# Normalisation factors: reciprocal square root on the Scalar engine with a shorter Newton correction on the Vector engine, in the helpers shared by all four norms

A Trainium2 kernel in raw Bass, reviewed for correctness before it was run.

## The reference

~~~python
import jax, jax.numpy as jnp
from jax import lax
import numpy as np
D_MODEL = 2048
BATCH = 1
SEQ = 256
DEPTH = 1
DEC_BATCH = 8
DEC_SEQ = 1
PAST_LEN = 256
PAGE_SIZE = 128
N_META = 16
SB_HEADS = 16
SB_HEAD_DIM = 64
D_ATTN = SB_HEADS * SB_HEAD_DIM
SB_SCALE = SB_HEAD_DIM ** -0.5
SB_BIAS_INIT = -7.0
Q_BLOCK = 128
D_CONV = D_MODEL // 2
CONV_WIDTH = 31
PEER_HEADS = 8
PEER_N_KEYS = 128
PEER_N_EXPERTS = PEER_N_KEYS * PEER_N_KEYS
PEER_QUERY_DIM = 256
PEER_HALF = PEER_QUERY_DIM // 2
PEER_TOPK = 16
PEER_TOKEN_CHUNK = 128
IN_COLS = 3 * D_ATTN + 2 * D_CONV + 2 * D_MODEL
SPLITS = (D_ATTN, 2 * D_ATTN, 3 * D_ATTN, 3 * D_ATTN + 2 * D_CONV, 3 * D_ATTN + 2 * D_CONV + D_MODEL)
RMS_EPS = 1e-6
LN_EPS = 1e-5
kernel_name = "hybrid_stickbreak_conformer_peer_step"
def rmsnorm(x, g):
    xf = x.astype(jnp.float32)
    y = xf * lax.rsqrt(jnp.mean(xf * xf, axis=-1, keepdims=True) + RMS_EPS)
    return (y * g.astype(jnp.float32)).astype(x.dtype)
def layernorm(x, g, b):
    xf = x.astype(jnp.float32)
    mu = jnp.mean(xf, axis=-1, keepdims=True)
    var = jnp.mean(jnp.square(xf - mu), axis=-1, keepdims=True)
    y = (xf - mu) * lax.rsqrt(var + LN_EPS)
    return (y * g.astype(jnp.float32) + b.astype(jnp.float32)).astype(x.dtype)
def split_projection(h, w_in):
    bsz, t = h.shape[0], h.shape[1]
    proj = jnp.einsum('btd,dc->btc', h, w_in)
    q, k, v, glu_in, gate_a, gate_c = jnp.split(proj, SPLITS, axis=-1)
    conv_in = glu_in[..., :D_CONV] * jax.nn.sigmoid(glu_in[..., D_CONV:])
    def heads(z):
        return z.reshape(bsz, t, SB_HEADS, SB_HEAD_DIM)
    return heads(q), heads(k), heads(v), conv_in, gate_a, gate_c
def stick_breaking(q, k, v, bias, q_pos, k_pos):
    z = jnp.einsum('bqhd,bshd->bhqs', q, k).astype(jnp.float32) * SB_SCALE
    z = z + bias.astype(jnp.float32)[None, :, None, None]
    visible = (k_pos[None, :] < q_pos[:, None])[None, None]
    log_1m = jnp.where(visible, jax.nn.log_sigmoid(-z), 0.0)
    tail = lax.cumsum(log_1m, axis=3, reverse=True) - log_1m
    a = jnp.where(visible, jnp.exp(jax.nn.log_sigmoid(z) + tail), 0.0)
    o = jnp.einsum('bhqs,bshd->bqhd', a.astype(v.dtype), v)
    return o.reshape(o.shape[0], o.shape[1], D_ATTN)
def sb_prompt(q, k, v, bias):
    bsz, t = q.shape[0], q.shape[1]
    n_blocks = (t - N_META) // Q_BLOCK
    key_pos = jnp.arange(t, dtype=jnp.int32)
    meta_pos = jnp.arange(N_META, dtype=jnp.int32)
    meta_out = stick_breaking(q[:, :N_META], k[:, :N_META], v[:, :N_META], bias, meta_pos, meta_pos)
    def block(b):
        start = N_META + b * Q_BLOCK
        qb = lax.dynamic_slice_in_dim(q, start, Q_BLOCK, axis=1)
        return stick_breaking(qb, k, v, bias, start + jnp.arange(Q_BLOCK, dtype=jnp.int32), key_pos)
    blocks = lax.map(block, jnp.arange(n_blocks, dtype=jnp.int32))
    real = jnp.moveaxis(blocks, 0, 1).reshape(bsz, n_blocks * Q_BLOCK, D_ATTN)
    return jnp.concatenate([meta_out, real], axis=1)
def conv_branch(padded, w_dw, b_dw, ln_g, ln_b):
    y = lax.conv_general_dilated(padded, w_dw[:, None, :], window_strides=(1,), padding='VALID',
                                 dimension_numbers=('NWC', 'WIO', 'NWC'), feature_group_count=D_CONV)
    y = y + b_dw
    return jax.nn.silu(layernorm(y, ln_g, ln_b))
def peer_ffn(h, w_query, sub_keys, expert_u, expert_v):
    shape = h.shape
    flat = h.reshape(-1, shape[-1])
    n = flat.shape[0]
    n_chunks = -(-n // PEER_TOKEN_CHUNK)
    flat = jnp.pad(flat, ((0, n_chunks * PEER_TOKEN_CHUNK - n), (0, 0)))
    def chunk(hc):
        qry = (hc @ w_query).reshape(-1, PEER_HEADS, 2, PEER_HALF)
        s = jnp.einsum('chpk,pnk->chpn', qry, sub_keys).astype(jnp.float32)
        s1, i1 = lax.top_k(s[:, :, 0], PEER_TOPK)
        s2, i2 = lax.top_k(s[:, :, 1], PEER_TOPK)
        cand_s = (s1[..., :, None] + s2[..., None, :]).reshape(-1, PEER_HEADS, PEER_TOPK * PEER_TOPK)
        cand_i = (i1[..., :, None] * PEER_N_KEYS + i2[..., None, :]).reshape(-1, PEER_HEADS, PEER_TOPK * PEER_TOPK)
        top_s, pos = lax.top_k(cand_s, PEER_TOPK)
        idx = jnp.take_along_axis(cand_i, pos, axis=-1)
        gate = jax.nn.softmax(top_s, axis=-1).astype(hc.dtype)
        act = jax.nn.gelu(jnp.einsum('cd,chkd->chk', hc, expert_u[idx]))
        return jnp.einsum('chk,chkd->cd', gate * act, expert_v[idx])
    out = lax.map(chunk, flat.reshape(n_chunks, PEER_TOKEN_CHUNK, shape[-1]))
    return out.reshape(-1, shape[-1])[:n].reshape(shape)
def layer_tail(x, attn, conv_act, gate_a, gate_c, w_pa, w_pc, w_o, g_ffn, w_query, sub_keys, expert_u, expert_v):
    branch_a = jnp.einsum('bta,ad->btd', attn, w_pa)
    branch_c = jnp.einsum('btc,cd->btd', conv_act, w_pc)
    mixed = jax.nn.sigmoid(gate_a) * branch_a + jax.nn.sigmoid(gate_c) * branch_c
    x = x + jnp.einsum('btd,de->bte', mixed, w_o)
    return x + peer_ffn(rmsnorm(x, g_ffn), w_query, sub_keys, expert_u, expert_v)
def setup_inputs(seed: int = 0) -> dict:
    key = jax.random.key(seed)
    ks = jax.random.split(key, 24)
    n_pages = PAST_LEN // PAGE_SIZE
    n_used = DEC_BATCH * n_pages
    n_pool = n_used + (n_used + 3) // 4
    f32 = jnp.float32
    def nrm(k, shape, scale):
        return jax.random.normal(k, shape, f32) * scale
    page_table = jax.random.permutation(ks[0], n_pool)[:n_used].reshape(DEC_BATCH, n_pages).astype(jnp.int32)
    return {
        'x_prompt': nrm(ks[1], (BATCH, SEQ, D_MODEL), 1.0),
        'x_sample': nrm(ks[2], (DEC_BATCH, DEC_SEQ, D_MODEL), 1.0),
        'cache_k': nrm(ks[3], (DEPTH, n_pool, PAGE_SIZE, SB_HEADS, SB_HEAD_DIM), 1.0),
        'cache_v': nrm(ks[4], (DEPTH, n_pool, PAGE_SIZE, SB_HEADS, SB_HEAD_DIM), 1.0),
        'state_conv': nrm(ks[5], (DEPTH, DEC_BATCH, CONV_WIDTH - 1, D_CONV), 0.5),
        'page_table': page_table,
        'meta_tokens': nrm(ks[6], (N_META, D_MODEL), 1.0),
        'norm_mix_g': 1.0 + nrm(ks[7], (DEPTH, D_MODEL), 0.02),
        'w_in': nrm(ks[8], (DEPTH, D_MODEL, IN_COLS), D_MODEL ** -0.5),
        'sb_bias': SB_BIAS_INIT + nrm(ks[22], (DEPTH, SB_HEADS), 0.1),
        'w_dw': nrm(ks[9], (DEPTH, CONV_WIDTH, D_CONV), CONV_WIDTH ** -0.5),
        'b_dw': nrm(ks[10], (DEPTH, D_CONV), 0.02),
        'conv_ln_g': 1.0 + nrm(ks[11], (DEPTH, D_CONV), 0.02),
        'conv_ln_b': nrm(ks[12], (DEPTH, D_CONV), 0.02),
        'w_branch_attn': nrm(ks[13], (DEPTH, D_ATTN, D_MODEL), D_ATTN ** -0.5),
        'w_branch_conv': nrm(ks[14], (DEPTH, D_CONV, D_MODEL), D_CONV ** -0.5),
        'w_out': nrm(ks[15], (DEPTH, D_MODEL, D_MODEL), D_MODEL ** -0.5),
        'norm_ffn_g': 1.0 + nrm(ks[16], (DEPTH, D_MODEL), 0.02),
        'w_query': nrm(ks[17], (DEPTH, D_MODEL, PEER_HEADS * PEER_QUERY_DIM), D_MODEL ** -0.5),
        'sub_keys': nrm(ks[18], (DEPTH, 2, PEER_N_KEYS, PEER_HALF), PEER_HALF ** -0.5),
        'expert_u': nrm(ks[19], (DEPTH, PEER_N_EXPERTS, D_MODEL), D_MODEL ** -0.5),
        'expert_v': nrm(ks[20], (DEPTH, PEER_N_EXPERTS, D_MODEL), 0.5 * PEER_HEADS ** -0.5),
        'norm_final_g': 1.0 + nrm(ks[21], (D_MODEL,), 0.02),
    }
def reference(x_prompt, x_sample, cache_k, cache_v, state_conv, page_table, meta_tokens, norm_mix_g, w_in,
              sb_bias, w_dw, b_dw, conv_ln_g, conv_ln_b, w_branch_attn, w_branch_conv, w_out, norm_ffn_g, w_query,
              sub_keys, expert_u, expert_v, norm_final_g):
    bsz = x_prompt.shape[0]
    dec_b, dec_s = x_sample.shape[0], x_sample.shape[1]
    past_len = page_table.shape[1] * cache_k.shape[2]
    meta = jnp.broadcast_to(meta_tokens[None].astype(x_prompt.dtype), (bsz, N_META, D_MODEL))
    xp = jnp.concatenate([meta, x_prompt], axis=1)
    xs = x_sample
    q_pos_s = past_len + jnp.arange(dec_s, dtype=jnp.int32)
    k_pos_s = jnp.arange(past_len + dec_s, dtype=jnp.int32)
    k_p_list, v_p_list, c_p_list, k_s_list, v_s_list, c_s_list = [], [], [], [], [], []
    for l in range(DEPTH):
        h = rmsnorm(xp, norm_mix_g[l])
        q, k, v, conv_in, gate_a, gate_c = split_projection(h, w_in[l])
        attn = sb_prompt(q, k, v, sb_bias[l])
        padded = jnp.concatenate([jnp.zeros((bsz, CONV_WIDTH - 1, D_CONV), conv_in.dtype), conv_in], axis=1)
        conv_act = conv_branch(padded, w_dw[l], b_dw[l], conv_ln_g[l], conv_ln_b[l])
        xp = layer_tail(xp, attn, conv_act, gate_a, gate_c, w_branch_attn[l], w_branch_conv[l], w_out[l],
                        norm_ffn_g[l], w_query[l], sub_keys[l], expert_u[l], expert_v[l])
        k_p_list.append(k)
        v_p_list.append(v)
        c_p_list.append(padded[:, -(CONV_WIDTH - 1):])
        hs = rmsnorm(xs, norm_mix_g[l])
        q_s, k_s, v_s, conv_in_s, gate_a_s, gate_c_s = split_projection(hs, w_in[l])
        k_past = cache_k[l][page_table].reshape(dec_b, past_len, SB_HEADS, SB_HEAD_DIM)
        v_past = cache_v[l][page_table].reshape(dec_b, past_len, SB_HEADS, SB_HEAD_DIM)
        k_all = jnp.concatenate([k_past, k_s], axis=1)
        v_all = jnp.concatenate([v_past, v_s], axis=1)
        attn_s = stick_breaking(q_s, k_all, v_all, sb_bias[l], q_pos_s, k_pos_s)
        padded_s = jnp.concatenate([state_conv[l].astype(conv_in_s.dtype), conv_in_s], axis=1)
        conv_act_s = conv_branch(padded_s, w_dw[l], b_dw[l], conv_ln_g[l], conv_ln_b[l])
        xs = layer_tail(xs, attn_s, conv_act_s, gate_a_s, gate_c_s, w_branch_attn[l], w_branch_conv[l], w_out[l],
                        norm_ffn_g[l], w_query[l], sub_keys[l], expert_u[l], expert_v[l])
        k_s_list.append(k_s)
        v_s_list.append(v_s)
        c_s_list.append(padded_s[:, -(CONV_WIDTH - 1):])
    y_prompt = rmsnorm(xp, norm_final_g)[:, N_META:]
    y_sample = rmsnorm(xs, norm_final_g)
    k_prompt = jnp.stack(k_p_list)
    v_prompt = jnp.stack(v_p_list)
    conv_prompt = jnp.stack(c_p_list)
    k_sample = jnp.stack(k_s_list)
    v_sample = jnp.stack(v_s_list)
    conv_sample = jnp.stack(c_s_list)
    return (y_prompt, y_sample, k_prompt, v_prompt, conv_prompt, k_sample, v_sample, conv_sample)
_drawn_inputs = setup_inputs
def setup_inputs(seed=0):
    import zlib
    import numpy as np
    out = dict(_drawn_inputs(seed))
    spreads = {}
    factors = {'cache_k': 3.058,
     'cache_v': 2.873,
     'sb_bias': 8.0,
     'b_dw': 3.749,
     'conv_ln_g': 4.952,
     'conv_ln_b': 5.439,
     'w_branch_attn': 2.854,
     'norm_ffn_g': 4.301,
     'norm_final_g': 2.759}
    for name, (base, spread) in spreads.items():
        noise = np.random.default_rng([zlib.crc32(name.encode()), seed]).standard_normal(out[name].shape)
        drawn = base * np.exp(spread * noise) if base else spread * noise
        out[name] = __import__('jax').numpy.asarray(drawn.astype(out[name].dtype))
    for name, factor in factors.items():
        out[name] = (out[name] * factor).astype(out[name].dtype)
    return out
~~~

## The kernel before

This version passed the check below.

Parts that the change does not touch are left out, as marked.

~~~python
from contextlib import ExitStack
import concourse.bass as bass
from concourse import mybir
F32 = mybir.dt.float32
F32R = mybir.dt.float32r
U32 = mybir.dt.uint32
I32 = mybir.dt.int32
ACT = mybir.ActivationFunctionType
ALU = mybir.AluOpType
AX_X = mybir.AxisListType.X
P = 128
D = 2048
KD = D // P
SEQ, DEC, META = 256, 8, 16
LIVE = SEQ + DEC
NT = LIVE + META
HEADS, HD = 16, 64
DA = HEADS * HD
KA = DA // P
DC = 1024
KC = DC // P
TAPS = 31
PAGES = 2
PH, PK = 8, 16
NK = 128
RMS_EPS, LN_EPS = 1e-6, 1e-5
HALF = 8
QT = HALF // 2
RAW, SPLIT = 4, 4
AHEAD = 3
T_IN, T_BR, T_OUT, T_QRY = 72, 16, 16, 16
PAIR_ATT = 24
PAIR_Q, PAIR_V, PAIR_GLU, PAIR_IN = 4, 12, 20, T_IN // 2
PAIR_BR = PAIR_IN + T_BR // 2
PAIR_OUT = PAIR_BR + T_OUT // 2
PAIR_QRY = PAIR_OUT + T_QRY // 2
PAIR_U = PAIR_QRY + NK // 2
HEAD_SPLITS = 28
DEC_PAIRS = 3
SPARE_TILE = 80
GROUPS = (16, 32)
TG = sum(GROUPS)
TD = LIVE - TG
TT, RT = 3, 2
NEG_BIG = -3.0e38
MASKED = -1.0e30
# ... lines 47 to 54 left out
def program(nc, ctx, weights, xT, gains, u_tiles, expert_v, v_rows, cache_k, cache_v, stateT, page_table, sb_bias,
# ... lines 56 to 71 left out
    gain = place("gain", at["iota"], [P, 3, KD])
    bias = place("bias", at["gain"], [P, HEADS])
    eps = place("eps", at["bias"], [P, 2])
    pages = place("pages", at["eps"], [P, DEC * PAGES], I32)
    page_f = place("page_f", at["pages"], [P, DEC * PAGES])
    part = place("part", at["page_f"], [P, 2])
# ... lines 78 to 90 left out
    gch = place("gch", at["sums"], [P, 3, TG])
    gw = place("gw", at["gch"], [P, TG])
    gu = place("gu", at["gw"], [P, TG])
    same = place("same", at["gu"], [P, TG])
    poff = place("poff", at["same"], [P, 3])
    assert at["poff"] <= early
    X = 38400
# ... lines 98 to 100 left out
    Y = X + 33792
# ... lines 102 to 109 left out
    Z = at["tmp"]
    h = [place("h_hi", Z, [P, KD, NT], F32R), place("h_lo", Z + 17920, [P, KD, NT], F32R)]
    PADC = TAPS - 1
# ... lines 113 to 127 left out
    GH = 4
    ZW, ZM = GH * 384, 256
# ... lines 130 to 155 left out
    QK = at["attn"]
# ... lines 157 to 163 left out
    rstd2 = place("rstd2", at["acc2"], [P, LIVE])
    root2 = place("root2", at["rstd2"], [P, LIVE])
    tmp2 = place("tmp2", at["root2"], [P, LIVE])
    raw2 = [place("raw2_hi", QK, [P, KD, LIVE], F32R), place("raw2_lo", QK + 16896, [P, KD, LIVE], F32R)]
    W = place("W", Y, [P, NK, TD])
# ... lines 169 to 196 left out
    SPARE_PAIR = spare // TD // 2
# ... lines 198 to 213 left out
    ps = ctx.enter_context(nc.psum_tensor("ps", [P, 8, 512], F32))
    u_dram = nc.dram_tensor("u_spill", [NK, P, TG], F32, kind="Internal").ap()
    u_rows = u_dram.rearrange("n p (t o) -> (n p t) o", o=1)
    w_dram = nc.dram_tensor("w_spill", [NK, P, TD], F32, kind="Internal").ap()
    w_cells = w_dram.rearrange("n p (t o) -> (n p t) o", o=1)
    g_dram = nc.dram_tensor("g_spill", [TG, 3, PH * PK], F32, kind="Internal").ap()
    q_dram = nc.dram_tensor("q_spill", [DEC, DA], F32, kind="Internal").ap()
    x2_dram = nc.dram_tensor("x2_spill", [P, KD, LIVE], F32, kind="Internal").ap()
    def sem(name):
        return ctx.enter_context(nc.semaphore(name))
# ... lines 224 to 228 left out
    steps = {"vec": 0, "act": 0}
    def vchain(ins):
        steps["vec"] += 1
        ins.then_inc(vec_step, 1)
    def vwait(dve):
        dve.wait_ge(vec_step, steps["vec"])
    a_halves = weights
# ... lines 236 to 245 left out
        act.wait_ge(mm_done, q0 + k + 1)
        nc.scalar.copy(hi[k % SPLIT][:], raw_quarter(k)).then_inc(hi_done, 1)
    def split_lo(dve, q0, k):
        dve.wait_ge(hi_done, q0 + k + 2 * RAW + 1)
        dve.wait_ge(mm_done, q0 + k + 1)
        nc.vector.tensor_tensor(lo[k % SPLIT][:], raw_quarter(k), hi[k % SPLIT][:].bitcast(F32),
                                ALU.subtract).then_inc(lo_done, 1)
    def tile_done(eng, i, b):
        eng.wait_ge(mm_done, 8 * i + 4 * b + 4 + SPLIT)
    def quarter_products(pe, q0, k, out, rhs, first, n, start, stop):
        pe.wait_ge(hi_done, q0 + k + 2 * RAW + 1)
        for j in range(QT):
            a = hi[k % SPLIT][:, j]
            pe.matmul(out, a, rhs[0][:, first + j, 0:n], start=start and j == 0, stop=False)
            pe.matmul(out, a, rhs[1][:, first + j, 0:n], start=False, stop=False)
        pe.wait_ge(lo_done, q0 + k + 2 * RAW + 1)
        for j in range(QT):
            m = pe.matmul(out, lo[k % SPLIT][:, j], rhs[0][:, first + j, 0:n], start=False,
                          stop=stop and j == QT - 1)
        m.then_inc(mm_done, 1)
    def pe_tile(pe, i, b, rhs, n, bank=None):
        for r in range(4):
            quarter_products(pe, 8 * i, 4 * b + r, ps[:, b if bank is None else bank, 0:n], rhs, QT * r, n,
                             r == 0, r == 3)
    def pe_pairs(pe, first, last, rhs, n):
        with pe.Fori(first, last) as i:
            for b in range(2):
                pe.wait_ge(tile_free[b], i + 1)
                pe_tile(pe, i, b, rhs, n)
    def four(split, eng, i, b):
        for k in range(4 * b + AHEAD, 4 * b + AHEAD + 4):
            split(eng, 8 * i, k)
    def act_pairs(act, first, last, even, odd):
        with act.Fori(first, last) as i:
            for b, read in ((0, even), (1, odd)):
                four(split_hi, act, i, b)
                if read:
                    tile_done(act, i, b)
                    read(i)
    sq_ready, sq_used, sum_ready, root_ready = sem("sq_ready"), sem("sq_used"), sem("sum_ready"), sem("root_ready")
    norm_ready, norm_hi, norm_lo = sem("norm_ready"), sem("norm_hi"), sem("norm_lo")
    CALL = (None, 0, KC, KC + KD)
    CALL_N = KD
    def pool_sum(pool, total, slots, j, call, n):
        pool.wait_ge(sq_ready, call + j + 1)
        if j >= 2:
            pool.wait_ge(sq_used, call + j)
        nc.gpsimd.tensor_tensor(total[:, 0:n], slots[:, 0, 0:n] if j == 1 else total[:, 0:n], slots[:, j % 4, 0:n],
                                ALU.add).then_inc(sq_used, 2 if j == 1 else 1)
    def pe_sum(pe, total, call, tiles, n):
        pe.wait_ge(sq_used, call + tiles)
        pe.matmul(ps[:, 7, 0:n], ones[:], total[:, 0:n], start=True, stop=True).then_inc(sum_ready, 1)
    def act_root(act, rt, nth, dim, e, n, at_bank=7):
        act.wait_ge(sum_ready, nth)
        nc.scalar.activation(rt[:, 0:n], ps[:, at_bank, 0:n], ACT.Sqrt, bias=eps[:, e:e + 1],
                             scale=1.0 / dim).then_inc(root_ready, 1)
    def dve_rstd(dve, n, rt, rs, tp, nth, dim, e, at_bank=7):
        dve.wait_ge(root_ready, nth)
        vchain(nc.vector.reciprocal(rs[:, 0:n], rt[:, 0:n]))
        vchain(nc.vector.tensor_scalar(tp[:, 0:n], ps[:, at_bank, 0:n], 1.0 / dim, eps[:, e:e + 1], ALU.mult, ALU.add))
        vwait(dve)
        vchain(nc.vector.scalar_tensor_tensor(out=rt[:, 0:n], in0=rs[:, 0:n], scalar=-0.5, in1=rs[:, 0:n],
                                              op0=ALU.mult, op1=ALU.mult))
        vwait(dve)
        vchain(nc.vector.tensor_tensor(rt[:, 0:n], rt[:, 0:n], tp[:, 0:n], ALU.mult))
        vwait(dve)
        vchain(nc.vector.scalar_tensor_tensor(out=rs[:, 0:n], in0=rt[:, 0:n], scalar=1.5, in1=rs[:, 0:n],
                                              op0=ALU.add, op1=ALU.mult))
        vwait(dve)
    def norm_scaled(src, slots, s, j, g, rs, n):
        nc.vector.scalar_tensor_tensor(out=slots[:, s, 0:n], in0=src[:, j, 0:n],
                                       scalar=gain[:, g, j:j + 1] if isinstance(j, int) else gain[:, g, bass.ds(j, 1)],
                                       in1=rs[:, 0:n], op0=ALU.mult, op1=ALU.mult).then_inc(norm_ready, 1)
    def norm_hi_part(act, parts, slots, s, j, count, n):
        act.wait_ge(norm_ready, count + 1)
        nc.scalar.copy(parts[0][:, j, 0:n], slots[:, s, 0:n]).then_inc(norm_hi, 1)
    def norm_lo_part(dve, parts, slots, s, j, count, n):
        dve.wait_ge(norm_hi, count + 1)
        nc.vector.tensor_tensor(parts[1][:, j, 0:n], slots[:, s, 0:n], parts[0][:, j, 0:n].bitcast(F32),
                                ALU.subtract).then_inc(norm_lo, 1)
    def pe_tile_follow(pe, i, b, rhs, n, ready, count):
        for r in range(4):
            pe.wait_ge(ready, count + QT * (r + 1))
            quarter_products(pe, 8 * i, 4 * b + r, ps[:, b, 0:n], rhs, QT * r, n, r == 0, r == 3)
    zeros_made, w_zeroed = sem("zeros_made"), sem("w_zeroed")
    x_in = [sem(f"x_in{c}") for c in range(4)]
    gain_in, vec_in, const_ready = sem("gain_in"), sem("vec_in"), sem("const_ready")
    raw_h_hi, raw_h_lo = sem("raw_h_hi"), sem("raw_h_lo")
    fill0, glu_done = sem("fill0"), sem("glu_done")
    x_sq_dve = sem("x_sq_dve")
    x_sq, x_sum, st_free, st_new = sem("x_sq"), sem("x_sum"), sem("st_free"), sem("st_new")
    rows_ready, part_ready, out_done, kv_done = sem("rows_ready"), sem("part_ready"), sem("out_done"), sem("kv_done")
    conv_done, tap_done = sem("conv_done"), sem("tap_done")
    page_in = [sem(f"page_in{s}") for s in range(4)]
    page_used, zd_done, q_tr, q8_done = sem("page_used"), sem("zd_done"), sem("q_tr"), sem("q8_done")
    q_out_dram, pick_done, epad_zero = sem("q_out_dram"), sem("pick_done"), sem("epad_zero")
    qb_in = [sem("qb_in0"), sem("qb_in1")]
    vm_ready, dec_out = sem("vm_ready"), sem("dec_out")
    d_act, d_vec, d_pe, d_vec2 = sem("d_act"), sem("d_vec"), sem("d_pe"), sem("d_vec2")
    bd_made, bd_ready, at_hi, at_lo = sem("bd_made"), sem("bd_ready"), sem("at_hi"), sem("at_lo")
    vt_ready, vn_ready, z_ready, zm_ready = sem("vt_ready"), sem("vn_ready"), sem("z_ready"), sem("zm_ready")
    last_ready = sem("last_ready")
    z_kept, z_masked, abs_done, e_done = sem("z_kept"), sem("z_masked"), sem("abs_done"), sem("e_done")
    sp_parts = sem("sp_parts")
    ln_done, sp_ready, t_ready, tm_ready = sem("ln_done"), sem("sp_ready"), sem("t_ready"), sem("tm_ready")
    t_added, a_ready, o_ready, o_done = sem("t_added"), sem("a_ready"), sem("o_ready"), sem("o_done")
    act_go, pe_go, dve_go = sem("act_go"), sem("pe_go"), sem("dve_go")
    NG = HEADS // GH
    NP = DEC * PAGES
    NORM_AT = [1, 2, 3, 4, 5, 7, 8, 9, 10, 11, 13, 14, 15, 16, 17, 18]
    LATER = 3
    def norm_at(step):
        return NORM_AT.index(step) if step in NORM_AT else None
    GATE_TILES = 2 * (PAIR_IN - PAIR_GLU)
    ZERO_N = 2 * NK // GATE_TILES
    PAIR_K = PAIR_Q + 1
    PAIR_SOFT = PAIR_K + DEC
    PAIR_PAGES = PAIR_SOFT + 2
    Z_AFTER = [-1, 7, 15, 23]
    T_AFTER = [4, 12, 20, 28]
    O_AFTER = [6, 14, 22, 30]
    EARLY = 5
# ... lines 368 to 382 left out
    TAPS_DONE = len(tap_at)
    tap_at.update({t: TAPS_DONE + n for n, t in enumerate(rest)})
    TAPS_LEFT = len(rest)
    TAPS_IN = 3 * [7, 6, 6, 4, 4, 4, 6, 7] + [8, 8, 7, 5, 4, 4, 6, 2]
    STATE_AT = [1, 4, 6, 9, 12, 14, 17, 20]
    assert sum(TAPS_IN) >= TAPS_LEFT and len(STATE_AT) == KC
    ZCOLS = [slice(0, (ZW + ZM) // 2), slice((ZW + ZM) // 2, ZW + ZM)]
# ... lines 390 to 402 left out
    with nc.Block() as block:
        @block.sync
        def _(sp):
# ... lines 406 to 413 left out
            for n in range(4, 2 * RAW):
                first_quarter(n)
            for t, src in ((dw, w_dwT), (cvec, conv_vecs), (bias, sb_bias), (pages, page_table)):
                sp.dma_start(t[:], src).then_inc(vec_in, 16)
            sp.dma_start(st[:, 0:KC * DEC * PADC], stateT.rearrange("p j b t -> p (j b t)")).then_inc(vec_in, 16)
# ... lines 419 to 435 left out
        def _(pool):
            pool.sem_inc(tile_free[0], 1)
            pool.sem_inc(tile_free[1], 1)
            nc.gpsimd.memset(ones[:], 1.0).then_inc(fill0, 1)
            nc.gpsimd.memset(eps[:, 0:1], RMS_EPS).then_inc(fill0, 1)
            nc.gpsimd.memset(eps[:, 1:2], LN_EPS).then_inc(fill0, 1)
            nc.gpsimd.memset(zeros[:], 0.0).then_inc(zeros_made, 1)
            nc.gpsimd.memset(ident[:], 0.0).then_inc(const_ready, 1)
# ... lines 444 to 521 left out
        def _(act):
            act.sem_inc(hi_done, 2 * RAW)
            act.wait_ge(fill0, 3)
            nc.scalar.activation(root[:, 0:2], eps[:], ACT.Copy, scale=1.0)
            act.wait_ge(gain_in, 16)
            def x_square(j):
# ... lines 528 to 559 left out
            def keep_z(g):
                act.wait_ge(z_ready, 2 * (g + 1))
                for i in (0, 2, 1, 3):
                    nc.scalar.activation(main_of(z, i), main_bank(i), ACT.Identity,
                                         bias=bias[:, GH * g + i:GH * g + i + 1]).then_inc(z_kept, 1)
                act.wait_ge(last_ready, 2 * (g + 1))
                for i in (0, 2, 1, 3):
                    nc.scalar.activation(last_of(z, i), last_bank(i), ACT.Identity,
                                         bias=bias[:, GH * g + i:GH * g + i + 1]).then_inc(z_kept, 1)
            def abs_z(g):
                act.wait_ge(z_masked, 3 * (g + 1))
# ... lines 571 to 574 left out
            def ln_z(g):
                act.wait_ge(e_done, g + 1)
                nc.scalar.activation(e[:], e[:], ACT.Ln, bias=1.0).then_inc(ln_done, 1)
            def exp_t(g):
                act.wait_ge(t_added, 2 * (g + 1))
# ... lines 580 to 594 left out
            for i in range(PAIR_V, PAIR_GLU):
# ... lines 596 to 602 left out
                for r in range(4):
# ... lines 604 to 607 left out
                    if i == PAIR_SOFT and r == 2:
                        act.wait_ge(d_act, 2)
                        nc.scalar.activation(ed[:], ed[:], ACT.Ln, bias=1.0).then_inc(d_act, 1)
                    if i == PAIR_PAGES and r == 0:
                        act.wait_ge(epad_zero, 1)
# ... lines 613 to 671 left out
        def _(pe):
# ... lines 673 to 680 left out
            for r in range(4):
                quarter_products(pe, 8, r, ps[:, 2, 0:LIVE], h2, QT * r, LIVE, r == 0, r == 3)
                if r == LATER - 1:
                    pe.wait_ge(x_sum, 3)
                    for j in range(QT):
                        m = pe.matmul(ps[:, 7, 0:NT], ones[:], sqs[:, j, :], start=j == 0, stop=j == QT - 1)
                    m.then_inc(sum_ready, 1)
            pe_tile(pe, 1, 1, h2, LIVE, 3)
            pe_pairs(pe, 2, PAIR_Q, h2, LIVE)
# ... lines 690 to 819 left out
        def _(dve):
# ... lines 821 to 875 left out
            dve.wait_ge(part_ready, 1)
            vchain(nc.vector.tensor_copy(page_f[:], pages[:]))
            vwait(dve)
            nc.vector.tensor_scalar(rows[:], page_f[:], float(P), part[:, 0:1], ALU.mult,
                                    ALU.add).then_inc(rows_ready, 1)
# ... lines 881 to 938 left out
            for i in range(PAIR_K, PAIR_GLU):
                b = i - PAIR_K
                for k in range(8):
# ... lines 942 to 947 left out
                    if i == PAIR_SOFT and k == 2:
                        dve.wait_ge(zd_done, NP)
                        vchain(nc.vector.tensor_tensor(zd[:], zd[:], spread(spread(bias[:], 1, PAGES), 1, DEC),
                                                       ALU.add))
                        vwait(dve)
                        nc.vector.tensor_scalar(sd[:], zd[:], 0.0, None, ALU.max).then_inc(d_vec, 1)
                    if i == PAIR_SOFT + 1 and k == 0:
# ... lines 955 to 957 left out
                    if i == PAIR_SOFT + 1 and k == 4:
# ... lines 959 to 962 left out
                        nc.vector.tensor_copy(tri16_r[:], tri16[:])
                        vchain(nc.vector.tensor_tensor(bm4[:], bias[0:GH * META].rearrange("p (g i) -> p g i", i=GH),
                                                       spread(m16[:], 1, NG), ALU.mult))
                        vwait(dve)
                        vchain(nc.vector.tensor_reduce(bm[:], bm4[:], AX_X, ALU.add))
                    if i == PAIR_PAGES and k == 1:
                        dve.wait_ge(d_pe, 1)
# ... lines 970 to 975 left out
                    if i > PAIR_V:
                        for j, tp in tap_order[i - 1 - PAIR_V][2 * k:2 * k + 2]:
                            early_tap(j, tp)
                if i >= PAIR_V:
                    glu_out(i - PAIR_V)
# ... lines 981 to 988 left out
            def state_conv(js):
                for j in js:
                    old = st[:, DEC * PADC * j:DEC * PADC * (j + 1)].rearrange("p (b t) -> p b t", t=PADC)
                    vchain(nc.vector.tensor_tensor(stp[:], old, spread(dw[:, j, 0:PADC], 1, DEC), ALU.mult))
                    vwait(dve)
                    vchain(nc.vector.tensor_reduce(yc[:, j, SEQ:LIVE], stp[:], AX_X, ALU.add))
                    vwait(dve)
            def state_newest():
                dve.sem_inc(st_free, 1)
                for j in range(KC):
                    vchain(nc.vector.scalar_tensor_tensor(out=yc[:, j, SEQ:LIVE], in0=stn[:, j, :],
                                                          scalar=dw[:, j, PADC:TAPS], in1=yc[:, j, SEQ:LIVE],
                                                          op0=ALU.mult, op1=ALU.add))
                vwait(dve)
                vchain(nc.vector.tensor_tensor(yc[:, :, SEQ:LIVE], yc[:, :, SEQ:LIVE], spread(cvec[:, 0, :], 2, DEC),
                                               ALU.add))
            def keep_values(g):
# ... lines 1006 to 1110 left out
    PAIR_CV = PAIR_IN + 4
    SIG = 4
# ... lines 1113 to 1128 left out
    def mid_gpsimd(pool):
# ... lines 1130 to 1135 left out
        for j in range(1, KC):
            pool_sum(pool, acc2, work2, j, CALL[1], LIVE)
        pool.wait_ge(sum_ready, 2)
        nc.gpsimd.memset(acc2[:], 0.0).then_inc(acc_zero, 1)
        pool.wait_ge(acc_zero, 1)
        with pool.Fori(0, KD // 2) as i:
            for b in range(2):
                pool.wait_ge(sq_ready, CALL[2] + 2 * i + b + 1)
                pool.wait_ge(sq_used, CALL[2] + 2 * i + b)
                pool.sem_inc(pool_go, 1)
                nc.gpsimd.tensor_tensor(acc2[:], acc2[:], work2[:, b, :], ALU.add).then_inc(sq_used, 1)
    def mid_scalar(act):
        def sigmoid(q):
            t = slice(SIG * q, SIG * (q + 1))
            nc.scalar.activation(gates[:, t, :], gates[:, t, :], ACT.Sigmoid).then_inc(sig_done, 1)
        sigmoid(0)
        for m in range(32):
            split_hi(act, 8 * (PAIR_IN + m // 8), m % 8 + AHEAD)
            if m in (0, 1):
                sigmoid(1 + m)
            if 4 <= m < 8:
                for j in (2 * (m - 4), 2 * (m - 4) + 1):
                    act.wait_ge(cen_done, j + 1)
                    if j >= 4:
                        act.wait_ge(sq_used, CALL[1] + j - 3)
                    nc.scalar.square(work2[:, j % 4, :], yc[:, j, :]).then_inc(sq_ready, 1)
            if m == 12:
                act_root(act, root2, 2, DC, 1, LIVE)
            if 13 <= m < 18:
                sigmoid(3 + m - 13)
            if 18 <= m < 22:
                for j in (2 * (m - 18), 2 * (m - 18) + 1):
                    act.wait_ge(nrm_done, j + 1)
                    nc.scalar.activation(yc[:, j, :], yc[:, j, :], ACT.Silu, bias=cvec[:, 2, j:j + 1],
                                         scale=cvec[:, 1, j:j + 1]).then_inc(silu_done, 1)
            if m in (23, 25):
                js = slice(KC // 2 * ((m - 23) // 2), KC // 2 * ((m - 23) // 2 + 1))
                act.wait_ge(silu_done, KC)
                nc.scalar.copy(cv_p[0][:, js], yc[:, js]).then_inc(cv_hi, 1)
        with act.Fori(PAIR_CV, PAIR_BR) as i:
            for b in range(2):
                four(split_hi, act, i, b)
                n = 2 * (i - PAIR_CV) + b
                act.wait_ge(mixed_done, n + 1)
                nc.scalar.copy(mx[0][:, bass.ds(2 * n, 2), :], gates[:, bass.ds(2 * n, 2), :]).then_inc(mx_hi, 1)
        with act.Fori(PAIR_BR, PAIR_OUT) as i:
            for b in range(2):
                four(split_hi, act, i, b)
                t = 2 * (i - PAIR_BR) + b
                act.wait_ge(x2_done, t + 1)
                act.sem_inc(act_go, 1)
                nc.scalar.activation(raw2[0][:, t, :], x[:, t, 0:LIVE], ACT.Copy, scale=gain[:, 1, bass.ds(t, 1)])\
                    .then_inc(raw2_hi, 1)
                act.wait_ge(sq_used, CALL[2] + t - 1)
                act.sem_inc(act_go, 1)
                nc.scalar.square(work2[:, b, :], x[:, t, 0:LIVE]).then_inc(sq_ready, 1)
        nc.scalar.activation(root2[:, 0:2], eps[:], ACT.Sqrt)
        four(split_hi, act, PAIR_OUT, 0)
        split_hi(act, 8 * PAIR_OUT, 4 + AHEAD)
        act_root(act, root2, 3, D, 0, LIVE)
        for k in range(1, 4):
            split_hi(act, 8 * PAIR_OUT, 4 + AHEAD + k)
            if k < 3:
                norm_hi_part(act, h2, work2, k - 1, k - 1, CALL_N + k - 1, LIVE)
        with act.Fori(PAIR_OUT + 1, PAIR_QRY) as i:
            for b in range(2):
                j = 2 * (i - PAIR_OUT) + b
                for k in range(4):
                    split_hi(act, 8 * i, 4 * b + AHEAD + k)
                    if k == 0:
                        norm_hi_part(act, h2, work2, b, j, CALL_N + j, LIVE)
    def mid_tensor(pe):
        def branch_tile(i, b, rhs):
            for r in range(4):
                quarter_products(pe, 8 * i, 4 * b + r, ps[:, 2 * b + r // 2, 0:LIVE], rhs,
                                 QT * (r % 2), LIVE, r % 2 == 0, r % 2 == 1)
        for n in range(8):
            i, b = PAIR_IN + n // 2, n % 2
            pe.wait_ge(tile_free[b], i + 1)
            if n == 0:
                pe.wait_ge(at_lo, 2)
                branch_tile(i, b, at_p)
                pe.wait_ge(mean_step, KC - 1)
                pe.matmul(ps[:, 6, 0:LIVE], ones[:], acc2[:], start=True, stop=True).then_inc(mu_ready, 1)
            else:
                branch_tile(i, b, at_p)
            if n == 2:
                pe_sum(pe, acc2, CALL[1], KC, LIVE)
        pe.wait_ge(cv_lo, 2)
        with pe.Fori(PAIR_CV, PAIR_BR) as i:
            for b in range(2):
                pe.wait_ge(tile_free[b], i + 1)
                branch_tile(i, b, cv_p)
        pe.wait_ge(tile_free[0], PAIR_BR + 1)
        pe_tile_follow(pe, PAIR_BR, 0, mx, LIVE, mx_lo, 0)
        pe.wait_ge(tile_free[1], PAIR_BR + 1)
        pe_tile(pe, PAIR_BR, 1, mx, LIVE)
        pe_pairs(pe, PAIR_BR + 1, PAIR_OUT, mx, LIVE)
        def scores(i, b):
            pe.wait_ge(tile_free[b], i + 2)
            pe.wait_ge(sc_done, 2 * (i - PAIR_OUT) + b + 1)
            for t in range(RT):
                m = pe.matmul(ps[:, 2 + b, P * t:P * t + P], qry[:, b, P * t:P * t + P], skT[:, b, :],
                              start=True, stop=True)
            m.then_inc(sc_ready, 1)
        pe.wait_ge(sk_in, 16)
        pe.wait_ge(tile_free[0], PAIR_OUT + 1)
        pe_tile_follow(pe, PAIR_OUT, 0, raw2, LIVE, raw2_lo, 0)
        pe_sum(pe, acc2, CALL[2], KD, LIVE)
        def query_tile(i, b, at=3):
            pe.wait_ge(tile_free[b], i + 1)
# ... lines 1247 to 1266 left out
    def mid_vector(dve):
        for m in range(32):
# ... lines 1269 to 1277 left out
            if m == 13:
                dve_rstd(dve, LIVE, root2, rstd2, tmp2, 2, DC, 1)
            if 14 <= m < 18:
                for j in (2 * (m - 14), 2 * (m - 14) + 1):
# ... lines 1282 to 1342 left out
        split_lo(dve, 8 * PAIR_OUT, 4 + AHEAD)
        dve_rstd(dve, LIVE, root2, rstd2, tmp2, 3, D, 0)
        query_out(PAIR_OUT, 0)
        for k in range(1, 4):
# ... lines 1347 to 1381 left out
    PAIR_H = PAIR_QRY + DEC_PAIRS
    PAIR_R = PAIR_H + PH * HEAD_SPLITS // 8
    BATCH = 1
    BATCHES = PH // BATCH
    PAIR_S = [PAIR_H + HEAD_SPLITS * BATCH * (b + 1) // 8 for b in range(BATCHES)]
    SOFT = 5
    CELLS = 16 * PH * PK
    CHUNKS = NK // 4
    PAIR_W = PAIR_U - 10
    UP_CHUNKS = 3 * (PAIR_U - 1 - PAIR_W) + 1
    DROWS = PH * DEC
    rows_zero = sem("rows_zero")
    SEL = 16 * (2 + 2 * PH)
    C0 = 4 * PAIR_U
    LATE = NK // 8 - 4
    FIRST = 4
    LATE_ADDS = [(0, 2, 4, 6), (0, 2, 4, 6), (0, 2, 4, 6), (0, 2, 3, 4)]
    assert CHUNKS - UP_CHUNKS == FIRST and 4 * (LATE - FIRST + 4) == TG and 3 * (NK // 8) == TG and GROUPS == (16, 32)
    SECOND = FIRST + GROUPS[0] // 4
    G_FIRST = [sum(GROUPS[:g]) for g in range(len(GROUPS))]
    def group_of(j):
        return max(g for g in range(len(GROUPS)) if j >= G_FIRST[g])
    THREE = 4 * (LATE - FIRST)
# ... lines 1405 to 1588 left out
                nc.gpsimd.memset(gacc[:], 0.0).then_inc(gacc_zero, 1)
    def experts_scalar(act):
        def gelu(i, b):
            n = 2 * (i - PAIR_QRY) + b
            nc.scalar.activation(W[:, bass.ds(n, 1), :], ps[:, b:b + 1, 0:TD], ACT.Gelu_apprx_tanh)
            act.wait_ge(u_out[b], 16 * (i - PAIR_QRY) + 1)
            act.sem_inc(act_go, 1)
            nc.scalar.activation(ust[b][:], ps[:, b, TD:LIVE], ACT.Gelu_apprx_tanh).then_inc(tile_free[b], 1)
        def w_part(c, p, i, k):
            if p == 0:
                act.wait_ge(w_mul, CHUNKS + 3 if isinstance(i, int) and i else UP_CHUNKS + 3)
            act.wait_ge(mm_done, 2 * C0 + 2 * c)
            nc.scalar.copy(whl[k // 2 % 2][:, :, 0], W[:, chunk(i, k), :]).then_inc(whi_done, 2)
        def exp_weights(b):
            act.wait_ge(soft, SOFT * b + 2)
            w = chosen[:, 2, 0:TT if b == 0 else RT, BATCH * b:BATCH * b + BATCH]
            nc.scalar.activation(w, w, ACT.Exp).then_inc(soft_act, 1)
        def up_pair(i, after):
            for k in range(8):
                split_hi(act, 8 * i, AHEAD + k)
                after(k)
                if k % 4 == 3:
                    tile_done(act, i, k // 4)
                    gelu(i, k // 4)
        def up_pairs(first, last):
            act_pairs(act, first, last, lambda i: gelu(i, 0), lambda i: gelu(i, 1))
        act.wait_ge(spill_done, 16)
        up_pair(PAIR_QRY, lambda k: None)
        ends = [PAIR_QRY] + PAIR_S
        for b in range(BATCHES):
            up_pairs(ends[b] + 1, ends[b + 1])
            up_pair(ends[b + 1], lambda k: exp_weights(b) if k == HEAD_SPLITS * (b + 1) % 8 + 2 else None)
        up_pairs(PAIR_R + 1, PAIR_R + 5)
        act.wait_ge(sel_out, SEL)
        up_pairs(PAIR_R + 5, PAIR_U - 1)
        up_pair(PAIR_U - 1, lambda k: w_part(0, 0, 0, 0) if k == 7 else None)
        def after_pass(p):
            if p == 0:
                for n, m in enumerate((1, 0, 3, 2)):
                    act.wait_ge(mm_done, 2 * C0 + 2 * NK + SPLIT - 1 + n // 2)
                    if n % 2:
                        act.wait_ge(acc_hi, m + 1)
                    nc.scalar.copy(half_sum[:, 2 * m:2 * m + 2, :],
                                   ps[:, bank(2 * m):bank(2 * m) + 2, TD:TD + LIVE]).then_inc(acc_lo, 1)
        def scaled(j):
            nc.scalar.activation(x2[:, j, :], x2[:, j, :], ACT.Copy, scale=gain[:, 2, j:j + 1]).then_inc(fin_gain, 1)
        def between(p, i, k):
            if p == 1 and isinstance(i, int) and i == LATE:
                act.wait_ge(acc_done, k // 2 + 1)
                nc.scalar.square(half_sum[:, k, :], x2[:, k, :]).then_inc(fin_sq, 1)
            if p == 1 and isinstance(i, int) and i == LATE + 1:
                act.wait_ge(fin_sq, k + 1)
                scaled(k)
        halves(act, w_part, split_hi, between, after_pass)
        nc.scalar.activation(gw[:, 0:2], eps[:], ACT.Sqrt)
        act.wait_ge(half_total, 2)
        for m in range(4):
            act.wait_ge(acc_done, 4 + m + 1)
            nc.scalar.square(half_sum[:, 2 * m:2 * m + 2, :], x2[:, HALF + 2 * m:HALF + 2 * m + 2, :]).then_inc(fin_sq, 1)
        act_root(act, fin_r[:, 0], 4, D, 0, LIVE, bank(0))
        act.wait_ge(fin_sq, HALF + 4)
        for j in range(HALF, KD):
            scaled(j)
    def experts_vector(dve):
        seen = {"split": 0, "steps": 0}
        def step(ins):
            seen["steps"] += 1
            ins.then_inc(route, 1)
        hooks = {}
        def lo_next(q0, n=1):
            for _ in range(n):
                split_lo(dve, q0, AHEAD + seen["split"])
                seen["split"] += 1
                if (q0, seen["split"]) in hooks:
                    hooks[q0, seen["split"]]()
        def top16(rows, tiles, scores, out, q0, base):
            def after():
                dve.wait_ge(route, base + seen["steps"])
                dve.sem_inc(route_seen, 1)
            def best8(dst, idx, src):
                lo_next(q0)
                step(nc.vector.max(dst, src))
                lo_next(q0)
                after()
                step(nc.vector.max_index(idx.bitcast(U32), dst, src))
            def drop8(dst, src):
                step(nc.vector.match_replace(src, dst, src, NEG_BIG))
                after()
            for t in range(tiles):
                for q in range(2):
                    part_, v, ix = scores[rows, t, q, :], top1[rows, t, q, :], idx1[rows, t, q, :]
                    best8(v[:, 0:8], ix[:, 0:8], part_)
                    drop8(v[:, 0:8], part_)
                    best8(v[:, 8:16], ix[:, 8:16], part_)
            lo_next(q0)
            after()
            ts = slice(0, tiles)
            c, m = cand[rows, ts], eq[rows, ts]
            step(nc.vector.tensor_tensor(c, spread(top1[rows, ts, 0, :], 3, PK), spread(top1[rows, ts, 1, :], 2, PK),
                                         ALU.add))
            step(nc.vector.tensor_copy(idx1f[rows, ts], idx1[rows, ts].bitcast(U32)))
            for t in range(tiles):
                part_, v, ix = cand[rows, t].rearrange("p a b -> p (a b)"), top2[rows, t], pos2[rows, t]
                lo_next(q0)
                after()
                step(nc.vector.max(v[:, 0:8], part_))
                after()
                step(nc.vector.max_index(ix[:, 0:8].bitcast(U32), v[:, 0:8], part_))
                drop8(v[:, 0:8], part_)
# ... lines 1698 to 1731 left out
        def soft_second(b):
# ... lines 1733 to 1735 left out
            dve.wait_ge(soft, SOFT * b + 3)
            nc.vector.reciprocal(back, total_w).then_inc(soft, 1)
            dve.wait_ge(soft, SOFT * b + 4)
            nc.vector.tensor_tensor(w, w, spread(back, 3, PK), ALU.mult).then_inc(soft, 1)
# ... lines 1740 to 1770 left out
        DEC_STEPS = seen["steps"]
# ... lines 1772 to 1807 left out
        def idx_from_sel():
            dve.wait_ge(sel_in, 16 * sum(P // n for n in GROUPS))
            nc.vector.tensor_copy(gidx[:, 0], gch[:, 0]).then_inc(idx_made, 1)
            for p in range(2):
                nc.vector.tensor_scalar(gidx[:, 1 + p], gch[:, 1], 2.0, float(p), ALU.mult,
                                        ALU.add).then_inc(idx_made, 1)
        def times_up(m, h, nth):
            dve.wait_ge(w_in[h], 16 * nth + 16)
            wv = W[:, bass.ds(4 * m, 4), :]
            nc.vector.tensor_tensor(wv, wv, wld[:, h], ALU.mult).then_inc(w_mul, 1)
        def w_part(c, p, i, k):
# ... lines 1819 to 1821 left out
            nc.vector.tensor_tensor(parts[:, :, 1], W[:, chunk(i, k), :], parts[:, :, 0].bitcast(F32),
                                    ALU.subtract).then_inc(wlo_done, 2)
        def add_rows(g, n, j, b, nth):
            dve.wait_ge(gat_in[b], 16 * nth + 16)
            dve.wait_ge(gat_used, n + 1)
            nc.vector.scalar_tensor_tensor(out=gacc[:, g], in0=gat[b][:], scalar=gw[:, bass.ds(j, 1)],
                                           in1=gacc[:, g], op0=ALU.mult, op1=ALU.add).then_inc(gat_used, 1)
        def weigh_rows(g):
            rows_of = slice(G_FIRST[g], G_FIRST[g] + GROUPS[g])
            dve.wait_ge(gu_in[g], 16 * GROUPS[g])
            nc.vector.tensor_tensor(gw[:, rows_of], gu[:, rows_of], gch[:, 2, rows_of], ALU.mult).then_inc(gw_made, 1)
            dve.wait_ge(gw_made, g + 1)
        weighed_groups = [0]
# ... lines 1835 to 1891 left out
        LAST = BATCHES - 1
# ... lines 1893 to 1931 left out
    def experts_tensor(pe):
# ... lines 1933 to 1975 left out
        for j in range(HALF):
            pe.wait_ge(fin_sq, HALF + j // 2 + 1)
            m = pe.matmul(ps[:, bank(0), 0:LIVE], ones[:], half_sum[:, j, :], start=False, stop=j == HALF - 1)
        m.then_inc(sum_ready, 1)
    with nc.Block() as block:
        @block.sync
# ... lines 1982 to 2000 left out
def build(nc, arrays):
    args = {}
    for name, v in arrays.items():
        args[name] = nc.dram_tensor(name, v.shape, mybir.dt.from_np(v.dtype), kind="ExternalInput").ap()
# ... lines 2005 to 2007 left out
    for name, shape in outs.items():
        args[name] = nc.dram_tensor(name, shape, F32, kind="ExternalOutput").ap()
# ... lines 2010 to 2061 left out
~~~

## The change

The two helpers `act_root` and `dve_rstd` produce 1/sqrt(mean square + eps) for the input norm, the convolution layer norm, the feed-forward norm and the final norm. The Scalar engine now evaluates `ACT.Abs_reciprocal_sqrt` directly, so the Vector engine no longer needs its `reciprocal`. One Newton step still refines the estimate. Its `var + eps` operand is computed as soon as the sum is in PSUM, alongside the table lookup, which shortens the serial chain before scaling can start. The two table-warming activations switch to the same function.

~~~diff
--- before.py
+++ after.py
@@ -296,21 +296,20 @@
         pe.wait_ge(sq_used, call + tiles)
         pe.matmul(ps[:, 7, 0:n], ones[:], total[:, 0:n], start=True, stop=True).then_inc(sum_ready, 1)
     def act_root(act, rt, nth, dim, e, n, at_bank=7):
         act.wait_ge(sum_ready, nth)
-        nc.scalar.activation(rt[:, 0:n], ps[:, at_bank, 0:n], ACT.Sqrt, bias=eps[:, e:e + 1],
+        nc.scalar.activation(rt[:, 0:n], ps[:, at_bank, 0:n], ACT.Abs_reciprocal_sqrt, bias=eps[:, e:e + 1],
                              scale=1.0 / dim).then_inc(root_ready, 1)
     def dve_rstd(dve, n, rt, rs, tp, nth, dim, e, at_bank=7):
+        dve.wait_ge(sum_ready, nth)
+        vchain(nc.vector.tensor_scalar(tp[:, 0:n], ps[:, at_bank, 0:n], 1.0 / dim, eps[:, e:e + 1], ALU.mult, ALU.add))
         dve.wait_ge(root_ready, nth)
-        vchain(nc.vector.reciprocal(rs[:, 0:n], rt[:, 0:n]))
-        vchain(nc.vector.tensor_scalar(tp[:, 0:n], ps[:, at_bank, 0:n], 1.0 / dim, eps[:, e:e + 1], ALU.mult, ALU.add))
-        vwait(dve)
-        vchain(nc.vector.scalar_tensor_tensor(out=rt[:, 0:n], in0=rs[:, 0:n], scalar=-0.5, in1=rs[:, 0:n],
+        vchain(nc.vector.scalar_tensor_tensor(out=rs[:, 0:n], in0=rt[:, 0:n], scalar=-0.5, in1=rt[:, 0:n],
                                               op0=ALU.mult, op1=ALU.mult))
         vwait(dve)
-        vchain(nc.vector.tensor_tensor(rt[:, 0:n], rt[:, 0:n], tp[:, 0:n], ALU.mult))
+        vchain(nc.vector.tensor_tensor(rs[:, 0:n], rs[:, 0:n], tp[:, 0:n], ALU.mult))
         vwait(dve)
-        vchain(nc.vector.scalar_tensor_tensor(out=rs[:, 0:n], in0=rt[:, 0:n], scalar=1.5, in1=rs[:, 0:n],
+        vchain(nc.vector.scalar_tensor_tensor(out=rs[:, 0:n], in0=rs[:, 0:n], scalar=1.5, in1=rt[:, 0:n],
                                               op0=ALU.add, op1=ALU.mult))
         vwait(dve)
     def norm_scaled(src, slots, s, j, g, rs, n):
         nc.vector.scalar_tensor_tensor(out=slots[:, s, 0:n], in0=src[:, j, 0:n],
@@ -1188,9 +1187,9 @@
                     .then_inc(raw2_hi, 1)
                 act.wait_ge(sq_used, CALL[2] + t - 1)
                 act.sem_inc(act_go, 1)
                 nc.scalar.square(work2[:, b, :], x[:, t, 0:LIVE]).then_inc(sq_ready, 1)
-        nc.scalar.activation(root2[:, 0:2], eps[:], ACT.Sqrt)
+        nc.scalar.activation(root2[:, 0:2], eps[:], ACT.Abs_reciprocal_sqrt)
         four(split_hi, act, PAIR_OUT, 0)
         split_hi(act, 8 * PAIR_OUT, 4 + AHEAD)
         act_root(act, root2, 3, D, 0, LIVE)
         for k in range(1, 4):
@@ -1639,9 +1638,9 @@
             if p == 1 and isinstance(i, int) and i == LATE + 1:
                 act.wait_ge(fin_sq, k + 1)
                 scaled(k)
         halves(act, w_part, split_hi, between, after_pass)
-        nc.scalar.activation(gw[:, 0:2], eps[:], ACT.Sqrt)
+        nc.scalar.activation(gw[:, 0:2], eps[:], ACT.Abs_reciprocal_sqrt)
         act.wait_ge(half_total, 2)
         for m in range(4):
             act.wait_ge(acc_done, 4 + m + 1)
             nc.scalar.square(half_sum[:, 2 * m:2 * m + 2, :], x2[:, HALF + 2 * m:HALF + 2 * m + 2, :]).then_inc(fin_sq, 1)
~~~

## The check

The check is the build for the chip, then a run in the instruction-level simulator with its race detector on. The run must end, and the outputs must be finite and agree with the reference within bounds. The ways it can end:

A. it passes
B. a data race: two accesses to the same memory (SBUF, PSUM or DRAM) that nothing orders, a PSUM bank conflict among them
C. a semaphore race: a wait that different increments can meet, or an increment or clear that is not ordered with a wait and can change what the wait sees
D. deadlock or hang: instructions wait on each other for ever, whether the build finds the cycle, the simulator stops, or the run times out
E. NaN or inf turns up in an output or on the way
F. wrong values: finite, but they differ from the reference by more than the check allows
G. a read of memory that was never written or still holds another tile's data, or an access out of bounds
H. the build refuses the kernel: no space, an operand or instruction that the hardware rules do not allow, or a check of the builder such as low-precision accumulation
I. the chip stops the program with an error

## The review, before the run

**PSUM sum bank (least trusted).** PE writes `ps[:, 7, 0:n]`, or `bank(0)` for the final norm, and signals `sum_ready`. Two engines read that bank.

- ACT runs `act.wait_ge(sum_ready, nth)` and then the activation over `ps[:, at_bank, 0:n]`.
- DVE now runs `dve.wait_ge(sum_ready, nth)` and then the `tensor_scalar` over the same `ps[:, at_bank, 0:n]`.

Before the change, DVE passed `dve.wait_ge(root_ready, nth)` first. `root_ready` is the increment on the ACT read, so the old reads were strictly ordered. Now that wait stands after the DVE read, and nothing orders the two reads within the helpers.

Both reads cover 128 partitions, all four quadrants of one bank. The Trainium skill's PSUM page says any two different engines on one bank and quadrant at once collide, ScalarE read with VectorE read included. Identical bytes do not excuse it.

**Can they overlap in time?** By the skill's cycle formulas, 264 fp32 columns cost ACT about (172+264)/1.2 = 363 ns and DVE about (120+264)/0.96 = 400 ns.

- Third norm: ACT goes from `split_hi(act, 8 * PAIR_OUT, 4 + AHEAD)` to `act_root`, while DVE first does the matching `split_lo`. That offset may separate the reads, but only by timing.
- Final norm: PE's sum depends on the last squares, which depend on DVE's `acc_done`. Both engines are then probably parked on `sum_ready` >= 4 and start together on `bank(0)`.

All four norms share the helper, so one overlapping pair is enough. The passing kernel takes care elsewhere: `after_pass` visits banks in the order `(1, 0, 3, 2)` and waits on `acc_hi` for every second one. The remaining doubt is whether the detector treats two reads of a PSUM bank as a conflict.

**Semaphore counts.** `sum_ready` gets one PE increment per norm, with waits at 1, 2, 3, 4. A second waiting engine consumes nothing, and Pool already waits on it at 2. `root_ready` still gets one increment per norm. `vec_step` counts are taken in Python by `vchain`, so dropping one instruction changes increments and waits together. No cycle is added: PE's sum does not need the moved DVE instruction.

**Vector chain.** The first product reads `rt` after `root_ready` and does not need `tp`. The next `vwait` covers both `tp` and `rs`. Each later read-after-write also has a `vwait`. `rt` is no longer overwritten by DVE, and its last reader is still the last instruction.

**Reuse.** `tp` is written earlier by one ACT latency. Between the sum and the root, ACT runs only splits, squares or the warm-up, none of which is seen to touch `tmp2`. The warm-up into `root2[:, 0:2]` has the same ordering as before. Later PE writes to the sum bank still follow both reads through the DVE output.

**Numerics.** With y the estimate and v = mean + eps, the code forms -0.5·y·y, multiplies by v, adds 1.5 and multiplies by y. That is the right Newton step. It squares the relative table error, so a table error like that of `Sqrt` vanishes below fp32 rounding. The argument is at least eps, so there is no zero or infinity. A per-token factor also scales all PEER scores of that token together, so it barely disturbs top-k.

**Function and tables.** The skill warns about `Rsqrt` and `Reciprocal`; this is another member. A missing enum entry or an unimplemented function would stop the build or simulation; nothing shown settles this. It replaces `Sqrt` at the visible sites, so table-set count should not grow. Shapes and dtypes are unchanged, and PSUM is only read.

A 0.31, B 0.56, C 0.01, D 0.01, E 0.01, F 0.03, G 0.01, H 0.05, I 0.01

Forecast: B.

## The result

The version failed with a data race.

~~~text
PsumBankConflict: PSUM bank conflict (core 0): Activation READ(ps) and the earlier DVE READ(ps) both use PSUM bank 7, partitions 0-31, and nothing orders them: the earlier instruction is DVE instruction #39 and engine Activation is only synchronized with DVE instructions through #34. Two engines may not access one 2048-byte PSUM bank within the same 32-partition quadrant at the same time, reads included and whether or not their bytes overlap (here partitions 0-127 on DVE and 0-127 on Activation): the bank is one single-ported RAM per partition and the hardware does not arbitrate. On trn2 the NEFF runs to completion and NRT reports TRAINIUM_NC_ERROR_TYPE_PSUM_COLLISION (NRT_EXEC_COMPLETED_WITH_ERR, code 1004), a colliding read can return corrupted data and a colliding Activation or DVE write is mostly dropped; measured for every pairing of a PE write, an Activation read or write and a DVE read or write in one block, clean across quadrants and across banks. Order the two with a semaphore wait, or put them on different banks. (neuron-cc's scheduler fences such pairs, in a pass concourse does not run; Tile serializes the accesses to each PSUM bank.)
Prior Instruction I-5621 : DVE TensorScalarPtr wait:S[sum_ready]>=1 out=[dt.float32@tmp_95_set:[[280, 128], [1, 280]]] in=[dt.float32@ps_set+3584:[[4096, 128], [1, 280]], 0.00048828125, dt.float32@eps_63_set:[[2, 128], [1, 1]]] op0=AluOpType.mult reverse0=False op1=AluOpType.add reverse1=False apply_transpose=False is_tensor_scalar_addr=False is_scalar_tensor_tensor=False is_tensor_tensor_scan=False negate_second_output=False  update:S[vec_step]++1
Current Instruction I-856 : ACT Activation wait:S[sum_ready]>=1 out=[dt.float32@root_94_set:[[280, 128], [1, 280]]] in=[dt.float32@ps_set+3584:[[4096, 128], [1, 280]], dt.float32@eps_63_set:[[2, 128], [1, 1]], 0.00048828125, 0] func=ActivationFunctionType.Abs_reciprocal_sqrt  update:S[root_ready]++1
~~~

## The repair

A later version passed the same check. Against the failing version:

~~~diff
--- before.py
+++ after.py
@@ -294,21 +294,20 @@
                                 ALU.add).then_inc(sq_used, 2 if j == 1 else 1)
     def pe_sum(pe, total, call, tiles, n):
         pe.wait_ge(sq_used, call + tiles)
         pe.matmul(ps[:, 7, 0:n], ones[:], total[:, 0:n], start=True, stop=True).then_inc(sum_ready, 1)
     def act_root(act, rt, nth, dim, e, n, at_bank=7):
         act.wait_ge(sum_ready, nth)
         nc.scalar.activation(rt[:, 0:n], ps[:, at_bank, 0:n], ACT.Abs_reciprocal_sqrt, bias=eps[:, e:e + 1],
                              scale=1.0 / dim).then_inc(root_ready, 1)
     def dve_rstd(dve, n, rt, rs, tp, nth, dim, e, at_bank=7):
-        dve.wait_ge(sum_ready, nth)
+        dve.wait_ge(root_ready, nth)
         vchain(nc.vector.tensor_scalar(tp[:, 0:n], ps[:, at_bank, 0:n], 1.0 / dim, eps[:, e:e + 1], ALU.mult, ALU.add))
-        dve.wait_ge(root_ready, nth)
         vchain(nc.vector.scalar_tensor_tensor(out=rs[:, 0:n], in0=rt[:, 0:n], scalar=-0.5, in1=rt[:, 0:n],
                                               op0=ALU.mult, op1=ALU.mult))
         vwait(dve)
         vchain(nc.vector.tensor_tensor(rs[:, 0:n], rs[:, 0:n], tp[:, 0:n], ALU.mult))
         vwait(dve)
         vchain(nc.vector.scalar_tensor_tensor(out=rs[:, 0:n], in0=rs[:, 0:n], scalar=1.5, in1=rt[:, 0:n],
                                               op0=ALU.add, op1=ALU.mult))
         vwait(dve)
     def norm_scaled(src, slots, s, j, g, rs, n):
~~~

## Why

**What fails.** In the changed `dve_rstd`, the Vector engine runs `dve.wait_ge(sum_ready, nth)` and then reads `ps[:, at_bank, 0:n]` with `tensor_scalar`. In `act_root`, the Scalar engine also waits on `sum_ready` at `nth` and reads the same columns of the same bank. Both are released by the one PE increment, and within the helpers neither waits for the other.

Before the change, the first line of `dve_rstd` was `dve.wait_ge(root_ready, nth)`. `root_ready` is the increment attached to the Scalar read itself, so the Vector read followed it. The change moved that wait below the PSUM read, which removed the only edge that the helper gave between the two reads.

**How the message arises.** Both printed instructions wait on `S[sum_ready]>=1`, so `nth` is 1. Their scale is 0.00048828125, which is 1/2048, and they cover 280 columns, which is `NT` = 256 + 8 + 16. The pair therefore belongs to the first norm, over the input.

The offset `ps_set+3584` is 7 × 512, which is bank 7, the default `at_bank`. Each access covers partitions 0-127, and the report names the first quadrant.

The tool had taken the Vector read first, as DVE instruction #39. At its own read, Activation was synchronised with DVE only through #34. A Vector read issued after `sum_ready` cannot be among the work behind `sum_ready`, so that wait can never cover #39.

**Why two reads count.** The message says a bank is one single-ported RAM per partition and that reads are included. Whether the bytes overlap does not matter.

**The repair.** It deletes `dve.wait_ge(sum_ready, nth)` and puts `dve.wait_ge(root_ready, nth)` in front of the `tensor_scalar`. The Scalar read signals `root_ready` when it completes, so the Vector read starts afterwards. The matmul stays covered too, because the Scalar read itself waited on `sum_ready`.

This restores a real order in the machine and does not merely silence the check. The helper takes `nth` and `at_bank` as arguments, so the order holds at every call that pairs it with `act_root`. The price is the overlap of the `var + eps` step with the Scalar read, which was the purpose of hoisting it.

**What has no part in the fault.** `ACT.Abs_reciprocal_sqrt`, the two warm-up activations and the shorter Newton chain are unchanged by the repair, and the repaired version passed. That also shows that the function is accepted and that its values stay within the bounds.

**Not settled.** Only the first conflict is reported, so no run shows the other three norms separately. The report proves a missing order. It does not show that the two reads overlapped in time.

## On a chip

Yes, if the two reads overlap in time, which nothing shown measures. The Trainium skill's PSUM page reports that a ScalarE read with a VectorE read on one bank and quadrant raised the collision error on 20 of 20 executes on trn2, in a test where each engine issued 16 back-to-back accesses, mostly with wrong data in colliding reads; here such data would feed the normalisation factors of the tokens whose columns it hit.

## The review in hindsight

The review was right, and the deciding step was to ask what the moved wait had been ordering: "Now that wait stands after the DVE read, and nothing orders the two reads." It then closed the escape that both are reads by the skill's PSUM page.

One flaw is real. The review went on to ask "Can they overlap in time?", estimated durations and looked to the third and final norms. The report named the first norm and argued only from synchronisation counts: #39 against #34. A checker of this kind needs a missing order, so "one overlapping pair is enough" set the bar too high. Any call with both reads waiting only on `sum_ready`, and no earlier wait ordering one after the other, was enough, and the first norm is the earliest of them.

The time estimate bears on harm on a chip. It had no place in the forecast, and 0.31 for a pass was generous.

## What to carry to other kernels

When a wait is moved down past an instruction to start that instruction earlier, list everything the wait was ordering, including the partner engine's read of the same PSUM bank as well as the data dependence. Two engines released by one increment on the producing instruction are ordered by it after the producer but not against each other. On PSUM, order accesses by bank and quadrant and count reads against reads; judge the order from semaphores, without estimates of duration.
